# A change to a kernel

A Trainium2 kernel in Tile for eight cores. Each change is traced through the code before it is run; then its result is given, and at the end why.

## The inputs

From the reference program:

~~~python
D_MODEL = 2048
BATCH = 1
SEQ = 512
DEPTH = 1
CTX_LEN = 256
GRID_W = 64
EPS = 1e-6
MIX_W = D_MODEL
HY_W = D_MODEL // 4
MLA_HEADS = 8
MLA_DN = 128
MLA_DR = 64
MLA_DV = 128
MLA_W = MLA_HEADS * MLA_DV
Q_RANK = D_MODEL // 4
KV_RANK = D_MODEL // 8
POOL_W = D_MODEL // 4
POOL_WINDOWS = (2, 4, 8, 16)
N_POOL_GROUPS = len(POOL_WINDOWS)
POOL_GROUP = POOL_W // N_POOL_GROUPS
SHORT_CONV = 3
FILTER_EMB = 33
FILTER_BANDS = (FILTER_EMB - 1) // 2
FILTER_HIDDEN = 64
DECAY_TARGET = 1e-2
FAST_DECAY = 0.3
SLOW_DECAY = 1.5
ROPE_BASE = 10000.0
Q_BLOCK = 128
ATTN_SCALE = (MLA_DN + MLA_DR) ** -0.5
OFF_HY = 0
OFF_HY_G = OFF_HY + 3 * HY_W
OFF_Q = OFF_HY_G + HY_W
OFF_KV = OFF_Q + Q_RANK
OFF_KR = OFF_KV + KV_RANK
OFF_MLA_G = OFF_KR + MLA_DR
OFF_POOL = OFF_MLA_G + MLA_W
OFF_POOL_G = OFF_POOL + POOL_W
N_IN = OFF_POOL_G + POOL_W
kernel_name = "hybrid_hyena_mla_pool_prefix_dit"
~~~

The reference program's inputs, by name, type and shape, before any split over the cores:

~~~text
x: bfloat16 [1, 512, 2048]
c: bfloat16 [1, 2048]
ctx: bfloat16 [1, 256, 2048]
c_ctx: bfloat16 [2048]
norm_g: bfloat16 [1, 2048]
w_ada: bfloat16 [1, 2048, 6144]
b_ada: bfloat16 [1, 6144]
w_in: bfloat16 [1, 2048, 4928]
hy_conv_w: bfloat16 [1, 3, 1536]
hy_conv_b: bfloat16 [1, 1536]
hf_w1: bfloat16 [1, 33, 64]
hf_b1: bfloat16 [1, 64]
hf_freq: bfloat16 [1, 64]
hf_w2: bfloat16 [1, 64, 64]
hf_b2: bfloat16 [1, 64]
hf_w3: bfloat16 [1, 64, 2048]
hy_bias: bfloat16 [1, 2, 512]
q_norm_g: bfloat16 [1, 512]
w_uq: bfloat16 [1, 512, 1536]
kv_norm_g: bfloat16 [1, 256]
w_ukv: bfloat16 [1, 256, 2048]
w_pool: bfloat16 [1, 4, 128, 128]
pool_scale: bfloat16 [1, 512]
w_out: bfloat16 [1, 2048, 2048]
final_norm_g: bfloat16 [2048]
~~~

## The kernel

This version passes the check below. Parts that the changes do not touch are left out, as marked.

~~~python
import math
import numpy as np
import ml_dtypes
from concourse import mybir
import concourse.bass as bass
from concourse.masks import make_identity
BF = mybir.dt.bfloat16
F32 = mybir.dt.float32
F32R = mybir.dt.float32r
ALU = mybir.AluOpType
ACT = mybir.ActivationFunctionType
AX = mybir.AxisListType
# ... lines 13 to 32 left out
def _consts():
# ... lines 34 to 38 left out
    dft = np.stack([tiles(np.cos(ang)), tiles(np.sin(ang))], axis=1).astype(bf)
    phi = np.pi * (n + 0.5) / 1024
    ph = np.stack([np.cos(phi), np.sin(phi), -np.sin(phi)], 0).reshape(3, 4, 128).transpose(2, 0, 1)
    ph = np.ascontiguousarray(ph).astype(np.float32)
# ... lines 43 to 67 left out
    krt = np.zeros((8, 96, 64), np.float32)
    krt[:, 64:, :32] = 1.0
    for r in range(8):
        krt[r, :64, :32] = c[64 * r:64 * r + 64]
        krt[r, :64, 32:] = s[64 * r:64 * r + 64]
    sel = np.zeros((4, 96), np.float32)
    sel[0:2, 0:64] = 1.0
    sel[2:4, 64:96] = 1.0
    return dict(dft=dft, ph=ph, feats=feats, decay=decay, band=band, cs_q=cs_q, krt=krt, sel=sel)
class Mem:
# ... lines 78 to 82 left out
    def tile(self, shape, dt, name):
        n = mybir.dt.size(dt)
        for d in shape[1:]:
            n *= d
        n = -(-n // self.UNIT)
        best, off = None, 0
        while off + n <= self.LIMIT:
            late, hit = 0, None
            for u in range(off, off + n):
                f = self.freed[u]
                if f is None:
                    hit = u
                    break
                late = max(late, f)
            if hit is not None:
                off = hit + 1
                continue
            if best is None or late < best[0]:
                best = (late, off)
                if late == 0:
                    break
            off += 1 if n < 64 else 16
        assert best, (name, n * self.UNIT)
        off = best[1]
        self.freed[off:off + n] = [None] * n
        t = self.pool.tile(shape, dt, name=name, offset=off * self.UNIT)
        self.at[id(t)] = (off, n, t)
        return t
    def free(self, *tiles):
        self.clock += 1
        for t in tiles:
            off, n, _ = self.at.pop(id(t))
            self.freed[off:off + n] = [self.clock] * n
def kernel(tc, ins, outs):
    nc = tc.nc
    K = {k: nc.inline_tensor(v, name=f"cst_{k}") for k, v in _consts().items()}
    with nc.allow_non_contiguous_dma(reason="column slices"), \
            tc.sbuf_pool(name="sb", bufs=1) as sbp, tc.sbuf_pool(name="wk", bufs=2) as wk, \
            tc.psum_pool(name="pp", bufs=4) as pp, tc.psum_pool(name="ps2", bufs=2) as pp2:
        sb = Mem(sbp)
# ... lines 123 to 125 left out
        qall = sb.tile([128, 4, 512], F32R, name="qall")
# ... lines 127 to 129 left out
        shared = [modall[:], xall[:], kvall[:], qall[:], hpall[:]] + [m[:] for m in mlall] + [o[:] for o in oall]
        with tc.collective(replica_groups=G, shared_outs=shared, sems=14) as cc:
            with tc.manual_schedule():
                _body(tc, nc, ins, outs, K, cc, sb, wk, pp, pp2, modall, xall, kvall, qall, hpall, mlall, oall)
def _body(tc, nc, ins, outs, K, cc, sb, wk, pp, pp2, modall, xall, kvall, qall, hpall, mlall, oall):
    V, S, P, T = nc.vector, nc.scalar, nc.gpsimd, nc.tensor
# ... lines 136 to 138 left out
    pida = nc.scalar.partition_id()
    pidp = nc.gpsimd.partition_id()
    def h2v(ap):
        return ap.rearrange("p (h t) -> p h t", h=2)
    def ps(shape, dt=F32, name="ps"):
        return pp.tile(shape, dt, name=name, tag="ps")
# ... lines 145 to 149 left out
    def token(i):
        return P.memset(tok[0:1, i:i + 1], 0.0)
    W = ins["w_in"]
    wsrc = ins["w_ada"][0]
    LO, HI, ALLP = slice(0, 64), slice(64, 128), slice(0, 128)
    p64 = bass.ds(pid * 64, 64)
    bulk = []
    def pace(d, *after):
        for a in after:
            tc.add_manual_dep(d.ins, a.ins.name, SYNC, reason="paced load")
        return d
    def big(out, src, *after):
        d = nc.sync.dma_start(out=out, in_=src)
        bulk.append(d)
        pace(d, *bulk[-1 - DEPTH:-DEPTH], *after)
        return d
    def small(eng, shape, src, name, dt=BF):
        t = sb.tile(shape, dt, name=name)
        eng.dma_start(out=t[:], in_=src)
        return t
    def wcols(t, o, off, n, *after):
        big(t[:, :, o:o + n], W[0, :, bass.ds(pid * n + off, n)].rearrange("(k p) c -> p k c", p=128), *after)
    def whalf(t, off, h, *after):
        big(t[:, 8 * h:8 * h + 8], W[0, 1024 * h:1024 * h + 1024, off].rearrange("(k p) c -> p k c", p=128), *after)
    idb = sb.tile([128, 128], BF, name="idb")
    make_identity(nc, idb[:])
    onef = sb.tile([128, 128], F32, name="onef")
    V.memset(onef[:], 1.0)
    oneb = sb.tile([128, 128], BF, name="oneb")
    V.memset(oneb[:], 1.0)
    nhalf = sb.tile([128, 4], F32, name="nhalf")
    V.memset(nhalf[:], -0.5)
    idf = sb.tile([128, 128], F32, name="idf")
    V.tensor_copy(out=idf[:], in_=idb[:])
    def rsqrt(out, in_, scale, n):
# ... lines 185 to 187 left out
        V.tensor_scalar(out=tv, in0=in_, scalar1=scale, scalar2=EPS, op0=ALU.mult, op1=ALU.add)
        P.tensor_tensor(out=out, in0=tv, in1=nhalf[0:p, 0:n], op=ALU.pow)
# ... lines 190 to 192 left out
    def wload(t, o, off, n, h, *after):
        big(t[:, 8 * h:8 * h + 8, o:o + n], W[0, 1024 * h:1024 * h + 1024, bass.ds(pid * n + off, n)].rearrange("(k p) c -> p k c", p=128), *after)
    cvec = sb.tile([128, 2, 16], BF, name="cvec")
    S.dma_start(out=cvec[:, 0], in_=ins["c"][0].rearrange("(p k) -> p k", k=16))
    S.dma_start(out=cvec[:, 1], in_=ins["c_ctx"][:].rearrange("(p k) -> p k", k=16))
    own = sb.tile([96, 2048], BF, name="own")
    nc.sync.dma_start(out=own[0:64], in_=ins["x"][0, p64, :])
    wada = sb.tile([128, 16, 512], BF, name="wada")
    wads = []
    for part in range(2):
        for h in range(2):
            wad = nc.sync.dma_start(out=wada[:, 8 * h:8 * h + 8, 256 * part:256 * part + 256],
                              in_=wsrc[:, bass.ds(pid * 256 + 2048 * part, 256)].rearrange("(p k) n -> p k n", k=16)[:, 8 * h:8 * h + 8])
            wads.append(wad)
    nc.sync.dma_start(out=own[64:96], in_=ins["ctx"][0])
    wkv = sb.tile([128, 16, 320], BF, name="wkv")
    kvl = []
    for h in range(2):
        kvl.append(nc.sync.dma_start(out=wkv[:, 8 * h:8 * h + 8], in_=W[0, 1024 * h:1024 * h + 1024, 2560:2880].rearrange("(k p) c -> p k c", p=128)))
    hfw1 = small(S, [33, 64], ins["hf_w1"][0], "hfw1")
    hfw2 = small(S, [64, 64], ins["hf_w2"][0], "hfw2")
    feats = small(S, [33, 512], K["feats"][:, :], "feats", F32)
# ... lines 215 to 229 stand in the diff
    cb = ins["hy_conv_b"].rearrange("k (g c) -> k g c", c=512)
    P.dma_start(out=prmB[0:3].rearrange("k (g c) -> k g c", g=2), in_=cw[:, 0:2, bass.ds(pidp * 64, 64)])
    P.dma_start(out=prmB[3:4].rearrange("k (g c) -> k g c", g=2), in_=cb[:, 0:2, bass.ds(pidp * 64, 64)])
    P.dma_start(out=prmB[4:7, 64:128], in_=cw[:, 2, bass.ds(pidp * 64, 64)])
    P.dma_start(out=prmB[7:8, 64:128], in_=cb[:, 2, bass.ds(pidp * 64, 64)])
    P.dma_start(out=prmB[4:5, 0:64], in_=ins["pool_scale"][:, :])
    junk = sb.tile([96, 2048], BF, name="junk")
    ss_o = sb.tile([96, 1], F32, name="ss_o")
    r_o = sb.tile([96, 1], F32, name="r_o")
    ownT = sb.tile([128, 16, 64], BF, name="ownT")
    for h in range(2):
        po = ps([128, 8, 64], BF, name="po")
        for k in range(8):
            T.transpose(po[:, k], own[0:64, 128 * (8 * h + k):128 * (8 * h + k) + 128], idb[0:64, 0:64])
        V.tensor_copy(out=ownT[:, 8 * h:8 * h + 8], in_=po[:])
    ce = sb.tile([128, 2, 16], F32, name="ce")
    S.activation(out=ce[:], in_=cvec[:], func=ACT.Silu)
    S.activation(out=junk[0:64], in_=own[0:64], func=ACT.Square, accum_out=ss_o[0:64])
    cs4 = sb.tile([128, 2, 2, 16], BF, name="cs4")
    V.tensor_copy(out=cs4[:, 0], in_=ce[:])
    V.tensor_tensor(out=cs4[:, 1], in0=ce[:], in1=cs4[:, 0], op=ALU.subtract)
    w1f = sb.tile([33, 64], F32, name="w1f")
    w2f = sb.tile([64, 64], F32, name="w2f")
    V.tensor_copy(out=w1f[:], in_=hfw1[:])
    V.tensor_copy(out=w2f[:], in_=hfw2[:])
    fp = sb.tile([64, 3], F32, name="fp")
    V.tensor_copy(out=fp[:], in_=prmF[:])
# ... lines 257 to 267 stand in the diff
        V.tensor_scalar(out=a[:], in0=pin, scalar1=fp[:, bcol:bcol + 1], scalar2=fr[:, 0:1], op0=ALU.add, op1=ALU.mult)
        V.tensor_scalar(out=b[:], in0=a[:], scalar1=MAGIC, scalar2=MAGIC, op0=ALU.add, op1=ALU.subtract)
        V.tensor_tensor(out=a[:], in0=a[:], in1=b[:], op=ALU.subtract)
        S.activation(out=out, in_=a[:], func=ACT.Sin, scale=2 * math.pi)
    h1 = sb.tile([64, 512], F32, name="h1")
    h2 = sb.tile([64, 512], BF, name="h2")
    p1 = ps([64, 512], name="p1")
# ... lines 275 to 288 stand in the diff
            T.matmul(modp[:, ct], lhsT=wada[:, kk, 128 * ct:128 * ct + 128], rhs=cs4[:, :, :, kk].rearrange("p a b -> p (a b)"),
                     start=kk == 0, stop=kk == 15)
    m1 = sb.tile([128, 4, 4], F32, name="m1")
    V.tensor_copy(out=m1[:], in_=modp[:])
    m2 = sb.tile([128, 4, 2], F32, name="m2")
    V.tensor_tensor(out=m2[:], in0=m1[:, :, 0:2], in1=m1[:, :, 2:4], op=ALU.add)
    V.tensor_tensor(out=m2[:], in0=m2[:], in1=prA[:, 0:4].unsqueeze(2).to_broadcast([128, 4, 2]), op=ALU.add)
    mv = msg[:, 0:8].rearrange("p (j f) -> p j f", j=2)
    V.scalar_tensor_tensor(out=mv[:, :, 0:2], in0=m2[:, 2:4], scalar=1.0, in1=prA[:, 4:6].unsqueeze(2).to_broadcast([128, 2, 2]),
                           op0=ALU.add, op1=ALU.mult)
# ... lines 299 to 304 stand in the diff
    decay = small(P, [128, 4, 64], K["decay"][bass.ds(pidp, 1)].rearrange("a p j c -> (a p) j c"), "decay", F32)
    S.activation(out=junk[64:96], in_=own[64:96], func=ACT.Square, accum_out=ss_o[64:96])
    ctxT = sb.tile([128, 16, 32], BF, name="ctxT")
    poc = ps([128, 16, 32], BF, name="poc")
# ... lines 309 to 315 stand in the diff
    for h in range(2):
        wload(wA, 0, 0, 64, h, [sent, xsent][h])
        wload(wA, 64, 512, 64, h)
    wC = sb.tile([128, 16, 128], BF, name="wC")
    for h in range(2):
        wload(wC, 0, 2048, 64, h)
    for h in range(2):
        wload(wC, 64, 1536, 64, h)
    wukv = sb.tile([128, 2, 256], BF, name="wukv")
    big(wukv[:], ins["w_ukv"][0].rearrange("(k p) c -> p k c", p=128))
    wuq = sb.tile([128, 4, 192], BF, name="wuq")
    big(wuq[:], ins["w_uq"][0].rearrange("(p j) c -> p j c", j=4))
    dft = sb.tile([128, 2, 4, 512], BF, name="dft")
    for i in range(2):
        big(dft[:, i], K["dft"][:, i])
    wB = sb.tile([128, 16, 128], BF, name="wB")
    wcols(wB, 0, 4416, 64)
# ... lines 333 to 346 stand in the diff
    hk = sb.tile([128, 16, 96], F32, name="hk")
    hh = sb.tile([128, 16, 100], BF, name="hh")
    hl = sb.tile([128, 16, 100], BF, name="hl")
    shv = mod[:, :, 2:4]
    hh4 = hh[:, :, 96:100].rearrange("p k (a b) -> p k a b", b=2)
    V.memset(hl[:, :, 96:100], 0.0)
    pkv = ps([100, 320], name="pkv")
    def kv_scale(q):
        kq = slice(4 * q, 4 * q + 4)
        V.tensor_tensor(out=hk[:, kq, 0:64], in0=ownT[:, kq], in1=mod[:, kq, 0:1].to_broadcast([128, 4, 64]), op=ALU.mult)
        V.tensor_tensor(out=hk[:, kq, 64:96], in0=ctxT[:, kq], in1=mod[:, kq, 1:2].to_broadcast([128, 4, 32]), op=ALU.mult)
        S.copy(out=hh[:, kq, 0:96], in_=hk[:, kq])
    def kv_low(q):
        kq = slice(4 * q, 4 * q + 4)
        V.tensor_tensor(out=hl[:, kq, 0:96], in0=hk[:, kq], in1=hh[:, kq, 0:96], op=ALU.subtract)
    def kv_mm(q):
        for w, first, last in ((hh, q == 0, False), (hl, False, q == 3)):
            for k in range(4 * q, 4 * q + 4):
                T.matmul(pkv[:], lhsT=w[:, k], rhs=wkv[:, k], start=first and k == 0, stop=last and k == 15)
    kv_scale(0)
    V.tensor_copy(out=hh4[:, :, :, 0], in_=shv)
    V.tensor_tensor(out=hh4[:, :, :, 1], in0=shv, in1=hh4[:, :, :, 0], op=ALU.subtract)
    for q in range(4):
        if q < 3:
            kv_scale(q + 1)
        kv_low(q)
    S.copy(out=rbc[:].rearrange("p (r t) -> p r t", r=8), in_=modall[:, :, 8:72])
# ... lines 374 to 380 stand in the diff
    shw = sb.tile([100, 320], F32R, name="shw")
    ub = sb.tile([96, 320], F32, name="ub")
    ukv = sb.tile([96, 320], F32, name="ukv")
    ss_k = sb.tile([96, 1], F32, name="ss_k")
    r_k = sb.tile([96, 1], F32, name="r_k")
    kvr = sb.tile([96, 384], F32, name="kvr")
    kc = sb.tile([96, 2, 32], F32, name="kc")
    kss = sb.tile([96, 2, 32], F32, name="kss")
    skv = sb.tile([128, 3, 96], F32R, name="skv")
    pkb = ps([96, 320], name="pkb")
# ... lines 391 to 397 stand in the diff
            hi = xall[:, :, k, :].rearrange("p (h r) t -> p h r t", h=2)
            if eng is S:
                S.mul(out=ho, in_=hi, mul=mod[:, k, 0:1])
# ... lines 401 to 407 stand in the diff
    modulate(V, 5, 6)
    modulate(S, 7)
    modulate(V, 8, 9)
    modulate(S, 10)
    modulate(V, 11, 12)
    modulate(S, 13)
    modulate(V, 14, 15)
    bs = sb.tile([128, 4], F32, name="bs")
    def cols(w, mids={}):
        pc = pp2.tile([128, 2, 512], F32, name="pc", tag="sc")
        for k in range(16):
            if k in mids:
                mids[k]()
            T.matmul(pc[:, 0, 0:258], lhsT=w[:, k], rhs=hT[:, k, 0, 0:258], start=k == 0, stop=k == 15)
            T.matmul(pc[:, 1, 0:256], lhsT=w[:, k], rhs=hT[:, k, 1, 0:256], start=k == 0, stop=k == 15)
        return pc
    def bsum(i, pc):
        V.tensor_reduce(out=bs[:, i:i + 1], in_=pc[:, 0, 256:258], axis=AX.X, op=ALU.add)
    def silu_gate(pc, p, i, name, dt, tanh=False):
        t = sb.tile([128, 512], F32, name=name + "_u")
        V.tensor_tensor(out=h2v(t[p]), in0=pc[p, :, 0:256], in1=rb2[p], op=ALU.mult)
        g = sb.tile([128, 512], dt, name=name)
        if tanh:
            V.tensor_scalar(out=t[p], in0=t[p], scalar1=bs[p, i:i + 1], scalar2=0.5, op0=ALU.add, op1=ALU.mult)
            th = sb.tile([128, 512], F32, name=name + "_t")
            S.activation(out=th[p], in_=t[p], func=ACT.Tanh)
            V.scalar_tensor_tensor(out=g[p], in0=th[p], scalar=1.0, in1=t[p], op0=ALU.add, op1=ALU.mult)
            sb.free(th)
        else:
            S.activation(out=g[p], in_=t[p], func=ACT.Silu, bias=bs[p, i:i + 1])
        sb.free(t)
        return g
    def conv_in(pc, i, p, c0, out):
        up_ = sb.tile([128, 514], F32, name=f"upad{i}")
        V.memset(up_[p, 0:1], 0.0)
        V.memset(up_[p, 513:514], 0.0)
        V.tensor_tensor(out=h2v(up_[p, 1:513]), in0=pc[p, :, 0:256], in1=rb2[p], op=ALU.mult)
        V.tensor_scalar(out=up_[p, 1:513], in0=up_[p, 1:513], scalar1=bs[p, i:i + 1], scalar2=None, op0=ALU.add)
        S.activation(out=out[p], in_=up_[p, 0:512], func=ACT.Identity, scale=prB[p, c0:c0 + 1], bias=prB[p, c0 + 3:c0 + 4])
        return up_
    def conv_tap(up_, j, p, c0, out):
        V.scalar_tensor_tensor(out=out[p], in0=up_[p, j:j + 512], scalar=prB[p, c0 + j:c0 + j + 1], in1=out[p], op0=ALU.mult, op1=ALU.add)
    kf = sb.tile([128, 4, 2, 2, 64], F32, name="kf")
    sqk = sb.tile([128, 4, 2, 2, 64], BF, name="sqk")
    ab = sb.tile([128, 4, 2, 2, 64], BF, name="ab")
    p3s = []
    def mid_a():
        for h in range(2):
            p3 = ps([128, 2, 256], name="p3")
# ... lines 457 to 463 stand in the diff
    V.tensor_tensor(out=kc[:], in0=kin, in1=krt[:, 0:32].unsqueeze(1).to_broadcast([96, 2, 32]), op=ALU.mult)
    V.tensor_tensor(out=kss[:], in0=kin, in1=krt[:, 32:64].unsqueeze(1).to_broadcast([96, 2, 32]), op=ALU.mult)
    V.tensor_tensor(out=kvr[:, 256:288], in0=kc[:, 0], in1=kss[:, 1], op=ALU.subtract)
    V.tensor_tensor(out=kvr[:, 288:320], in0=kc[:, 1], in1=kss[:, 0], op=ALU.add)
    sb.free(hk, hl, ctxT, wkv, h1, ownT)
    wq32 = sb.tile([128, 16, 64], F32, name="wq32")
    wqp = sb.tile([128, 16, 128], BF, name="wqp")
    P.tensor_tensor(out=wq32[:], in0=wC[:, :, 0:64], in1=mod[:, :, 0:1].to_broadcast([128, 16, 64]), op=ALU.mult)
    rsqrt(r_k[:], ss_k[:], 1.0 / 256, 1)
    V.tensor_copy(out=kvr[:, 320:384], in_=kvr[:, 256:320])
    def taps(h):
        js = slice(2 * h, 2 * h + 2)
        for j in range(2):
            V.tensor_tensor(out=kf[:, 2 * h + j].rearrange("p o d c -> p (o d) c"), in0=p3s[h][:, j].rearrange("p (e c) -> p e c", c=64),
                            in1=decay[:, 2 * h + j:2 * h + j + 1].to_broadcast([128, 4, 64]), op=ALU.mult)
        if h == 0:
            V.memset(kf[0:1, 0, :, 1], 0.0)
    taps(0)
    taps(1)
    V.tensor_scalar(out=kvr[:, 0:256], in0=ukv[:, 0:256], scalar1=r_k[:, 0:1], scalar2=None, op0=ALU.mult)
    pkt = ps([128, 3, 96], name="pkt")
    pn1 = ps([128, 1], name="pn1")
    def mid_c1():
        for i in range(3):
            T.transpose(pkt[:, i], kvr[:, 128 * i:128 * i + 128], idf[0:96, 0:96])
        S.copy(out=skv[:], in_=pkt[:])
        gather(kvall[:], skv[:], s_kv, "R p j f -> S p R j f")
    def mid_c2():
        for i in range(8):
# ... lines 493 to 514 stand in the diff
    V.tensor_scalar(out=dgn[:], in0=idf[:], scalar1=rn1[:, 0:1], scalar2=2.0 / 1024, op0=ALU.mult, op1=ALU.mult)
    fold = sb.tile([128, 64], F32R, name="fold")
    V.tensor_tensor(out=fold[:], in0=idf[:, 0:64], in1=idf[:, 64:128], op=ALU.add)
    sb.free(shw, ub, ukv, kvr, junk, hh, wq32, upA)
    wadag = sb.tile([128, 16, 256], BF, name="wadag")
    wuf = sb.tile([128, 4, 256], F32R, name="wuf")
    wpair = wuq[:, :, 128:192].rearrange("p j (i e) -> p j e i", e=2)
    gf = sb.tile([128, 2, 4], F32, name="gf")
    def gfb(i, *shape):
        g = gf[:, i].unsqueeze(2)
        for _ in shape[1:]:
            g = g.unsqueeze(3)
        return g.to_broadcast([128, 4] + list(shape))
    P.tensor_copy(out=gf[:, 0], in_=qng[:])
    P.tensor_scalar(out=gf[:, 1], in0=qng[:], scalar1=-1.0, scalar2=None, op0=ALU.mult)
    P.tensor_tensor(out=wuf[:, :, 0:128], in0=wuq[:, :, 0:128], in1=gfb(0, 128), op=ALU.mult)
    bsum(0, pcC)
    sgh = silu_gate(pcC, HI, 0, "sgh", BF)
    kvg = prB[:, 8:10]
    wkf = sb.tile([128, 2, 128], F32R, name="wkf")
    wvb = sb.tile([128, 2, 128], BF, name="wvb")
    for k in range(2):
        S.mul(out=wkf[:, k], in_=wukv[:, k, 0:128], mul=kvg[:, k:k + 1])
        S.mul(out=wvb[:, k], in_=wukv[:, k, 128:256], mul=kvg[:, k:k + 1])
    warm = sb.tile([128, 4], F32, name="warm")
    S.activation(out=warm[:], in_=nhalf[:], func=ACT.Exp)
    pq = ps([128, 512], name="pq")
    for k in range(16):
        T.matmul(pq[:], lhsT=wqp[:, k], rhs=xall[:, :, k, :], start=k == 0, stop=k == 15)
    sb.free(xall)
    pvx = ps([128, 4, 128], BF, name="pvx")
    for t in range(4):
        T.transpose(pvx[:, t], cvA[:, 128 * t:128 * t + 128], idb[:])
    pn = ps([128, 256], name="pn")
    T.matmul(pn[:, 128:256], lhsT=oneb[0:1], rhs=rows[:, 0:128], start=True, stop=True)
    T.matmul(pn[:, 0:128], lhsT=onef[:], rhs=dgn[:], start=True, stop=True)
    uq = sb.tile([128, 512], F32R, name="uq")
    V.tensor_tensor(out=uq[:], in0=pq[:], in1=rbc[:], op=ALU.mult)
    vx = sb.tile([128, 4, 128], BF, name="vx")
    V.tensor_copy(out=vx[:], in_=pvx[:])
    rn = sb.tile([128, 128], F32, name="rn")
    S.copy(out=rn[:], in_=pn[:, 0:128])
    hyb = sb.tile([128, 128], F32, name="hyb")
    S.mul(out=hyb[:], in_=pn[:, 128:256], mul=2.0 / 1024)
    HcHs = sb.tile([128, 2, 4, 128], F32, name="HcHs")
    ph2s = []
    def spec_mm(f):
        ph2 = ps([128, 4, 128], name="ph2")
        for cs in range(2):
            for j in range(4):
                T.matmul(ph2[:, 2 * cs:2 * cs + 2], lhsT=dft[:, cs, j, 128 * f:128 * f + 128], rhs=ab[:, j].rearrange("p a o c -> p (a o c)"),
                         start=j == 0, stop=j == 3)
        ph2s.append(ph2)
    def spec(f):
        ph2 = ph2s[f]
        tm = wk.tile([128, 2, 128], F32, name="tm")
        S.mul(out=tm[:, 0], in_=ph2[:, 0], mul=ph[:, 0, f:f + 1])
        S.mul(out=tm[:, 1], in_=ph2[:, 3], mul=ph[:, 0, f:f + 1])
        V.scalar_tensor_tensor(out=tm[:, 0], in0=ph2[:, 2], scalar=ph[:, 1, f:f + 1], in1=tm[:, 0], op0=ALU.mult, op1=ALU.add)
        V.scalar_tensor_tensor(out=tm[:, 1], in0=ph2[:, 1], scalar=ph[:, 2, f:f + 1], in1=tm[:, 1], op0=ALU.mult, op1=ALU.add)
# ... lines 575 to 583 stand in the diff
    qsent = token(2)
    ckb = sb.tile([128, 8, 2, 96], BF, name="ckb")
    P.tensor_copy(out=ckb[:], in_=kvall[:, :, 0:2, :].bitcast(F32))
    P.tensor_tensor(out=wuf[:, :, 128:192].rearrange("p j (e i) -> p j e i", e=2), in0=wpair, in1=gfb(0, 2, 32), op=ALU.mult)
    P.tensor_tensor(out=wuf[:, :, 192:224], in0=wpair[:, :, 1], in1=gfb(1, 32), op=ALU.mult)
    P.tensor_tensor(out=wuf[:, :, 224:256], in0=wpair[:, :, 0], in1=gfb(0, 32), op=ALU.mult)
    sb.free(wqp, uq, wC, cvA, wA, h2, kf, sqk, w3, decay)
    wo = sb.tile([128, 16, 256], BF, name="wo")
    for h in range(2):
        big(wadag[:, 8 * h:8 * h + 8],
            wsrc[:, bass.ds(pid * 256 + 4096, 256)].rearrange("(p k) n -> p k n", k=16)[:, 8 * h:8 * h + 8], qsent)
    wpr = sb.tile([128, 16, 128], BF, name="wpr")
    for h in range(2):
        whalf(wpr, bass.ds((pid // 2) * 128 + 3904, 128), h)
    wD = sb.tile([128, 16, 128], BF, name="wD")
    for h in range(2):
        whalf(wD, bass.ds(pid * 128 + 2880, 128), h)
    big(wo[0:64, 0:8], ins["w_out"][0, 1536:2048].rearrange("(k p) n -> p k n", p=64))
    big(wo[64:128, 0:8], ins["w_out"][0, 0:512].rearrange("(k p) n -> p k n", p=64))
    big(wo[:, 8:12], ins["w_out"][0, 512:1024].rearrange("(k p) n -> p k n", p=128))
    big(wo[:, 12:16], ins["w_out"][0, 1024:1536].rearrange("(k p) n -> p k n", p=128))
    band = sb.tile([128, 576], BF, name="band")
    big(band[:], K["band"][bass.ds(pid // 2, 1)].rearrange("a p c -> (a p) c"))
    wpl = sb.tile([128, 64], BF, name="wpl")
    nc.sync.dma_start(out=wpl[:], in_=ins["w_pool"][0, 0, :, bass.ds((pid % 2) * 64, 64)])
    xres = sb.tile([128, 4, 256], BF, name="xres")
    big(xres[:], ins["x"][0, :, bass.ds(pid * 256, 256)].rearrange("(t p) n -> p t n", p=128))
    spec_mm(1)
    spec(0)
    spec_mm(2)
    spec(1)
    Ys = [sb.tile([128, 2, 4, 128], BF, name=f"Y{o}") for o in range(2)]
    P.memset(Ys[1][:, :, :, 0:64], 0.0)
    spec_mm(3)
    spec(2)
    def forward(rhs_of):
        pf = ps([128, 2, 4, 64], name="pf")
        for cs in range(2):
            for f in range(4):
                for j in range(4):
                    T.matmul(pf[:, cs, f], lhsT=dft[:, cs, j, 128 * f:128 * f + 128], rhs=rhs_of(j), start=j == 0, stop=j == 3)
        return pf
    def product(pf, o):
        t1 = wk.tile([128, 2, 4, 64], F32, name="t1", bufs=1)
        t2 = wk.tile([128, 2, 4, 64], F32, name="t2", bufs=1)
        Y = Ys[o][:, :, :, 64:128]
        for cs in range(2):
            V.tensor_tensor(out=t1[:, cs], in0=pf[:, cs], in1=HcHs[:, 0, :, 64 * o:64 * o + 64], op=ALU.mult)
            V.tensor_tensor(out=t2[:, cs], in0=pf[:, cs], in1=HcHs[:, 1, :, 64 * o:64 * o + 64], op=ALU.mult)
        V.tensor_tensor(out=Y[:, 0], in0=t1[:, 0], in1=t2[:, 1], op=ALU.subtract)
        V.tensor_tensor(out=Y[:, 1], in0=t1[:, 1], in1=t2[:, 0], op=ALU.add)
        return Y
    pf1 = forward(lambda j: vx[:, j, 0:64])
    spec(3)
    sb.free(ab)
    knT = sb.tile([128, 768], F32R, name="knT")
    for h in range(2):
        pk = ps([128, 384], name="pk")
        for k in range(2):
            T.matmul(pk[:], lhsT=wkf[:, k], rhs=kvall[:, 4 * h:4 * h + 4, k, :], start=k == 0, stop=k == 1)
# ... lines 644 to 650 stand in the diff
        for i in range(4):
            for k in range(2):
                T.matmul(pv[:, i], lhsT=ckb[:, 4 * h + i, k], rhs=wvb[:, k], start=k == 0, stop=k == 1)
        S.copy(out=vv[:, 4 * h:4 * h + 4], in_=pv[:])
    sb.free(ckb, wvb, wukv)
    QT = sb.tile([128, 512], F32R, name="QT")
    QR = sb.tile([128, 512], F32R, name="QR")
    for i in range(2):
        pQ = ps([128, 512], name="pQ")
        for j in range(4):
            T.matmul(pQ[:], lhsT=wuf[:, j, 128 * i:128 * i + 128], rhs=qall[:, j], start=j == 0, stop=j == 3)
        if i == 0:
            S.copy(out=QT[:], in_=pQ[:])
        else:
            V.tensor_tensor(out=QR[:], in0=pQ[:], in1=csq[:], op=ALU.mult)
    prq = ps([128, 4], name="prq")
    for t in range(4):
        for j in range(4):
            T.matmul(prq[:, t:t + 1], lhsT=sqq[:, j, 128 * t:128 * t + 128], rhs=oneb[:, 0:1], start=j == 0, stop=j == 3)
    rq = sb.tile([128, 4], F32, name="rq")
    rsqrt(rq[:], prq[:], 1.0 / 512, 4)
    V.tensor_scalar(out=rq[:], in0=rq[:], scalar1=SCALE, scalar2=None, op0=ALU.mult)
    sb.free(wuq, wuf, sqq, csq)
    pz = ps([128, 4, 64], name="pz")
    for t in range(4):
        for i in range(8):
            T.matmul(pz[:, t], lhsT=dft[:, i // 4, i % 4, 128 * t:128 * t + 128], rhs=Y1[:, i // 4, i % 4], start=i == 0, stop=i == 7)
# ... lines 678 to 689 left out
        V.tensor_reduce(out=mx[:], in_=sc[:, :, 0:384], axis=AX.XY, op=ALU.max)
        nb = wk.tile([128, 1], F32, name="nb")
        V.scalar_tensor_tensor(out=nb[:], in0=mx[:], scalar=-1.0, in1=rq[:, t:t + 1], op0=ALU.mult, op1=ALU.mult)
        Pm = wk.tile([128, 768], BF, name="Pm")
        sm = wk.tile([128, 1], F32, name="sm")
        S.activation(out=Pm[:].rearrange("p (h n) -> p h n", h=2), in_=sc[:, :, 0:384], func=ACT.Exp, scale=rq[:, t:t + 1], bias=nb[:, 0:1], accum_out=sm[:])
# ... lines 696 to 699 left out
        V.reciprocal(out=rs[:], in_=d["sm"][:])
        Pn = wk.tile([128, 768], BF, name="Pn")
        V.tensor_scalar(out=Pn[:], in0=d["Pm"][:], scalar1=rs[:, 0:1], scalar2=None, op0=ALU.mult)
        d["Pn"] = Pn
    def turn_p(t, pT=None):
        pT = pT or ps([96, 8, 128], BF, name="pT")
        for r in range(8):
            T.transpose(pT[:, r], st[t]["Pn"][:, 96 * r:96 * r + 96], idb[:])
        st[t]["pT"] = pT
    def take_p(t):
        pT = st[t]["pT"]
        PT = wk.tile([96, 8, 128], BF, name="PT", bufs=4)
        V.tensor_copy(out=PT[:, 0:4], in_=pT[:, 0:4])
        S.copy(out=PT[:, 4:8], in_=pT[:, 4:8])
        st[t]["PT"] = PT
    def values(t):
        pa = ps([128, 128], name="pa")
        for r in range(8):
            T.matmul(pa[:], lhsT=vv[:, r], rhs=st[t]["PT"][:, r], start=r == 0, stop=r == 7)
        ml = wk.tile([128, 128], BF, name="ml", bufs=4)
        V.tensor_tensor(out=ml[:], in0=pa[:], in1=sgm[:, 128 * t:128 * t + 128], op=ALU.mult)
        gather(mlall[t][:], ml[:], s_ml[t], "R p f -> S p R f")
    scores(0)
    soft(0)
    V.tensor_tensor(out=z[:], in0=pz[:], in1=vx[:, :, 64:128], op=ALU.mult)
    norm_p(0)
    def mid_b():
        turn_p(0)
        scores(1)
    pcB = cols(wB, {12: mid_b})
    take_p(0)
    soft(1)
    bsum(2, pcB)
    cvB = sb.tile([128, 512], BF, name="cvB")
    upB = sb.tile([128, 514], F32, name="upB")
    ug = sb.tile([64, 512], F32, name="ug")
    tg = sb.tile([64, 512], F32, name="tg")
    sgp = sb.tile([64, 512], BF, name="sgp")
    V.tensor_tensor(out=h2v(upB[HI, 1:513]), in0=pcB[HI, :, 0:256], in1=rb2[HI], op=ALU.mult)
    V.tensor_tensor(out=h2v(ug[:]), in0=pcB[LO, :, 0:256], in1=rb2[LO], op=ALU.mult)
    V.memset(upB[HI, 0:1], 0.0)
    V.memset(upB[HI, 513:514], 0.0)
    V.tensor_scalar(out=upB[HI, 1:513], in0=upB[HI, 1:513], scalar1=bs[HI, 2:3], scalar2=None, op0=ALU.add)
    S.activation(out=cvB[HI], in_=upB[HI, 0:512], func=ACT.Identity, scale=prB[HI, 4:5], bias=prB[HI, 7:8])
    V.tensor_scalar(out=ug[:], in0=ug[:], scalar1=bs[LO, 2:3], scalar2=0.5, op0=ALU.add, op1=ALU.mult)
    S.activation(out=tg[:], in_=ug[:], func=ACT.Tanh)
    norm_p(1)
# ... lines 747 to 761 stand in the diff
    conv_tap(upB, 1, HI, 4, cvB)
# ... lines 763 to 769 stand in the diff
    gx2 = sb.tile([128, 512], F32, name="gx2")
    P.tensor_tensor(out=gx2[HI], in0=sgh[HI], in1=cvB[HI], op=ALU.mult)
    V.scalar_tensor_tensor(out=sgp[:], in0=tg[:], scalar=1.0, in1=ug[:], op0=ALU.add, op1=ALU.mult)
    for r in (8, 12, 0, 4):
        fold_gate(r, r + 4)
    norm_p(2)
# ... lines 776 to 790 stand in the diff
    sgm = sb.tile([128, 512], F32, name="sgm")
    def gate_mm(h, ks):
        n = 258 - 2 * h
        for k in ks:
            T.matmul(pcD[h][:, 0:n], lhsT=wD[:, k], rhs=hT[:, k, h, 0:n], start=k == 0, stop=k == 15)
    def gate(h):
        if h == 0:
            V.tensor_reduce(out=bs[:, 3:4], in_=pcD[0][:, 256:258], axis=AX.X, op=ALU.add)
        t = wk.tile([128, 256], F32, name="gu")
        V.tensor_tensor(out=t[:], in0=pcD[h][:, 0:256], in1=rbc[:, 256 * h:256 * h + 256], op=ALU.mult)
        V.tensor_scalar(out=t[:], in0=t[:], scalar1=bs[:, 3:4], scalar2=0.5, op0=ALU.add, op1=ALU.mult)
        th = wk.tile([128, 256], F32, name="gt_")
        S.activation(out=th[:], in_=t[:], func=ACT.Tanh)
        V.scalar_tensor_tensor(out=sgm[:, 256 * h:256 * h + 256], in0=th[:], scalar=1.0, in1=t[:], op0=ALU.add, op1=ALU.mult)
# ... lines 805 to 814 stand in the diff
        T.matmul(pd[:, lo:hi], lhsT=up[:, j], rhs=band[:, o:o + hi - lo], start=j == 0, stop=j == 3, skip_group_check=True)
    S.copy(out=dT[:], in_=pd[:])
# ... lines 817 to 845 stand in the diff
        pout.append(px)
        T.matmul(px, lhsT=idb[:], rhs=xres[:, t], start=True, stop=False, skip_group_check=True)
        for r in range(8):
            T.matmul(px, lhsT=hpall[:, r, 128 * t:128 * t + 128], rhs=wo[:, r], start=False, stop=False, skip_group_check=True)
    def out_mla(t):
        px = pout[t]
        for r in range(8):
            T.matmul(px, lhsT=mlall[t][:, r], rhs=wo[:, 8 + r], start=False, stop=r == 7, skip_group_check=True)
        om = wk.tile([128, 257], BF, name="om", bufs=4)
        sx = wk.tile([128, 1], F32, name="sx")
        jk = wk.tile([128, 256], BF, name="jk")
        S.activation(out=jk[:], in_=px, func=ACT.Square, accum_out=sx[:])
        V.tensor_tensor(out=om[:, 0:256], in0=px, in1=fg[:], op=ALU.mult)
        V.tensor_copy(out=om[:, 256:257], in_=sx[:])
        gather(oall[t][:], om[:], s_o[t], "R p f -> S p R f")
    def norm(t):
        so = wk.tile([128, 1], F32, name="so")
        V.tensor_reduce(out=so[:], in_=oall[t][:, :, 256:257], axis=AX.XY, op=ALU.add)
        sq = wk.tile([128, 1], F32, name="sq")
        S.activation(out=sq[:], in_=so[:], func=ACT.Sqrt, scale=1.0 / 2048, bias=epsb[:, 0:1])
        ro = wk.tile([128, 1], F32, name="ro", bufs=4)
        V.reciprocal(out=ro[:], in_=sq[:])
        st[t]["ro"] = ro
    def store(t):
        for h in range(1 + t // 3):
            rr = slice(0, 8) if t < 3 else slice(4 * h, 4 * h + 4)
            fo = oall[t][:, rr, 0:256]
            V.tensor_scalar(out=fo, in0=fo, scalar1=st[t]["ro"][:, 0:1], scalar2=None, op0=ALU.mult)
            dst = outs[0][0, 128 * t:128 * t + 128, :].rearrange("p (r n) -> p r n", r=8)[:, rr]
# ... lines 875 to 881 stand in the diff
    norm(0)
    store(0)
    out_mla(2)
    out_hp(3)
    norm(1)
    store(1)
    out_mla(3)
    for t in range(2, 4):
        norm(t)
        store(t)
~~~

## The check

Each version is built for the chip and then run in the instruction-level simulator with its race detector on. The run must end, and the outputs must be finite and agree with the reference within bounds. A version can fail by a data race, a semaphore race, a deadlock, NaN or inf, wrong values, a read of memory that it has not written, or a refusal by the build. The simulator fills memory that was never written with NaN and refuses most reads of bytes that still belong to an earlier tile. Tile gives a tile its slot at its first write; tiles of one tag take their slots in the order in which the code first writes them, while other ready work may be reordered; a deadlock over slots is found when the kernel is built.

## Change 1, to the kernel above

~~~diff
--- before.py
+++ after.py
@@ -215,15 +215,15 @@
     prmF = sb.tile([64, 3], BF, name="prmF")
     for i, n in enumerate(("hf_b1", "hf_freq", "hf_b2")):
         P.dma_start(out=prmF[:, i:i + 1], in_=ins[n][0].unsqueeze(1))
-    prmA = sb.tile([6, 128], BF, name="prmA")
+    prmA = sb.tile([8, 128], BF, name="prmA")
     S.dma_start(out=prmA[4:6], in_=ins["norm_g"][0].rearrange("(j p) -> j p", j=2))
-    for i in range(2):
-        S.dma_start(out=prmA[2 * i:2 * i + 2], in_=ins["b_ada"][0, bass.ds(pida * 256 + 2048 * i, 256)].rearrange("(j p) -> j p", j=2))
+    for i in range(3):
+        o = (0, 2, 6)[i]
+        S.dma_start(out=prmA[o:o + 2], in_=ins["b_ada"][0, bass.ds(pida * 256 + 2048 * i, 256)].rearrange("(j p) -> j p", j=2))
     prmB = sb.tile([10, 128], BF, name="prmB")
     V.memset(prmB[:], 0.0)
     rows = sb.tile([1, 640], BF, name="rows")
     P.dma_start(out=rows[:, 0:128].rearrange("a (o c) -> a o c", o=2), in_=ins["hy_bias"][:, :, :])
-    P.dma_start(out=rows[:, 128:384], in_=ins["b_ada"][:, bass.ds(pidp * 256 + 4096, 256)])
     P.dma_start(out=rows[:, 384:640], in_=ins["final_norm_g"][:].unsqueeze(0))
     P.dma_start(out=prmB[8:10], in_=ins["kv_norm_g"][0].rearrange("(j p) -> j p", j=2))
     cw = ins["hy_conv_w"][0].rearrange("k (g c) -> k g c", c=512)
@@ -257,11 +257,6 @@
     fr = sb.tile([64, 1], F32, name="fr")
     V.tensor_scalar(out=fr[:], in0=fp[:, 1:2], scalar1=1.0 / (2 * math.pi), scalar2=None, op0=ALU.mult)
     rsqrt(r_o[0:64], ss_o[0:64], 1.0 / 2048, 1)
-    krt = small(P, [96, 64], K["krt"][bass.ds(pidp, 1)].rearrange("a p c -> (a p) c"), "krt", F32)
-    self_ = sb.tile([100, 96], F32, name="self")
-    P.dma_start(out=self_[96:100], in_=K["sel"][:, :])
-    qng = small(P, [128, 4], ins["q_norm_g"][0].rearrange("(p j) -> p j", j=4), "qng")
-    ph = small(P, [128, 3, 4], K["ph"][:, :, :], "ph", F32)
     def sine(pin, bcol, out):
         a = wk.tile([64, 512], F32, name="sin_a", bufs=1)
         b = wk.tile([64, 512], F32, name="sin_b", bufs=1)
@@ -275,14 +270,15 @@
     T.matmul(p1[:], lhsT=w1f[:], rhs=feats[:], start=True, stop=True)
     dgo = sb.tile([64, 64], F32, name="dgo")
     V.tensor_scalar(out=dgo[:], in0=idf[0:64, 0:64], scalar1=r_o[0:64, 0:1], scalar2=None, op0=ALU.mult)
-    pA = ps([128, 6], BF, name="pA")
-    T.transpose(pA[:], prmA[:], idb[0:6, 0:6])
+    pA = ps([128, 8], BF, name="pA")
+    T.transpose(pA[:], prmA[:], idb[0:8, 0:8])
     pro = ps([128, 64], name="pro")
     T.matmul(pro[:], lhsT=onef[0:64], rhs=dgo[:], start=True, stop=True)
-    prA = sb.tile([128, 6], F32, name="prA")
+    prA = sb.tile([128, 8], F32, name="prA")
     V.tensor_copy(out=prA[:], in_=pA[:])
     msg = sb.tile([128, 72], F32, name="msg")
     V.tensor_copy(out=msg[:, 8:72], in_=pro[:])
+    sine(p1[:], 0, h1[:])
     modp = ps([128, 4, 4], name="modp")
     for ct in range(4):
         for kk in range(16):
@@ -299,6 +295,11 @@
     V.tensor_copy(out=mv[:, :, 2:4], in_=m2[:, 0:2])
     gather(modall[:], msg[:], s_mod, "R p f -> S p R f")
     sent = token(0)
+    krt = small(P, [96, 64], K["krt"][bass.ds(pidp, 1)].rearrange("a p c -> (a p) c"), "krt", F32)
+    self_ = sb.tile([100, 96], F32, name="self")
+    P.dma_start(out=self_[96:100], in_=K["sel"][:, :])
+    qng = small(P, [128, 4], ins["q_norm_g"][0].rearrange("(p j) -> p j", j=4), "qng")
+    ph = small(P, [128, 3, 4], K["ph"][:, :, :], "ph", F32)
     pace(gather(xall[:], ownT[:], s_x, "R p k f -> S p R k f"), kvl[0])
     xsent = token(3)
     w3 = small(P, [64, 4, 64], ins["hf_w3"][0].rearrange("h (e c) -> h e c", c=512)[:, :, bass.ds(pidp * 64, 64)], "w3")
@@ -309,7 +310,6 @@
     for k in range(16):
         T.transpose(poc[:, k], own[64:96, 128 * k:128 * k + 128], idb[64:96, 64:96])
     V.tensor_copy(out=ctxT[:], in_=poc[:])
-    sine(p1[:], 0, h1[:])
     rsqrt(r_o[64:96], ss_o[64:96], 1.0 / 2048, 1)
     sb.free(own)
     wA = sb.tile([128, 16, 128], BF, name="wA")
@@ -333,14 +333,14 @@
     wcols(wB, 64, 1024, 64)
     csq = sb.tile([128, 512], F32, name="csq")
     big(csq[:], K["cs_q"][:, :])
-    screp = sb.tile([128, 16, 128], BF, name="screp")
-    P.tensor_copy(out=screp[:], in_=cs4[:, 0, 0].unsqueeze(2).to_broadcast([128, 16, 128]))
+    p2 = ps([64, 512], name="p2")
     pw = ps([128, 512], name="pw")
     for i in range(NWARM):
+        if i == 3:
+            T.matmul(p2[:], lhsT=w2f[:], rhs=h1[:], start=True, stop=True)
         T.matmul(pw[:], lhsT=oneb[:], rhs=wada[:, i], start=True, stop=True)
+    sine(p2[:], 2, h2[:])
     sb.free(wada, ce, feats)
-    p2 = ps([64, 512], name="p2")
-    T.matmul(p2[:], lhsT=w2f[:], rhs=h1[:], start=True, stop=True)
     V.tensor_copy(out=mod[:].rearrange("p (r j) f -> p r (j f)", j=2), in_=modall[:, :, 0:8])
     rbc = sb.tile([128, 512], F32, name="rbc")
     hT = sb.tile([128, 16, 2, 258], BF, name="hT")
@@ -374,7 +374,6 @@
     rb2 = h2v(rbc[:])
     kv_mm(0)
     kv_mm(1)
-    sine(p2[:], 2, h2[:])
     kv_mm(2)
     kv_mm(3)
     V.tensor_copy(out=hT[:, :, 0, 256:258], in_=hh4[:, :, 0, :])
@@ -391,7 +390,6 @@
     sel = sb.tile([100, 96], F32R, name="sel")
     P.tensor_copy(out=sel[96:100], in_=self_[96:100])
     S.copy(out=shw[96:100], in_=pkv[96:100])
-    T.matmul(pkb[:], lhsT=sel[96:100], rhs=shw[96:100], start=True, stop=True, tile_position=(96, 0))
     def modulate(eng, *ks):
         for k in ks:
             ho = hT[:, k, :, 0:256].rearrange("p h (r t) -> p h r t", t=64)
@@ -401,7 +399,6 @@
             else:
                 V.tensor_scalar(out=ho, in0=hi, scalar1=mod[:, k, 0:1], scalar2=None, op0=ALU.mult)
     modulate(S, 1)
-    S.copy(out=ub[:], in_=pkb[:])
     modulate(V, 0)
     modulate(V, 2, 3)
     modulate(S, 4)
@@ -457,7 +454,10 @@
             for j in range(2):
                 T.matmul(p3[:, j], lhsT=h2[:, 128 * (2 * h + j):128 * (2 * h + j) + 128], rhs=w3[:].rearrange("p e c -> p (e c)"), start=True, stop=True)
             p3s.append(p3)
-    pcA = cols(wA, {8: mid_a})
+    def mid_a0():
+        T.matmul(pkb[:], lhsT=sel[96:100], rhs=shw[96:100], start=True, stop=True, tile_position=(96, 0))
+    pcA = cols(wA, {3: mid_a0, 8: mid_a})
+    S.copy(out=ub[:], in_=pkb[:])
     V.scalar_tensor_tensor(out=ukv[:], in0=pkv[0:96], scalar=r_o[:, 0:1], in1=ub[:], op0=ALU.mult, op1=ALU.add)
     S.activation(out=junk[0:96, 0:256], in_=ukv[:, 0:256], func=ACT.Square, accum_out=ss_k[:])
     kin = ukv[:, 256:320].rearrange("p (i e) -> p e i", e=2)
@@ -493,22 +493,23 @@
             T.matmul(pn1[:], lhsT=sqk[:, i // 2, i % 2].rearrange("p o c -> p (o c)"), rhs=oneb[:, 0:1], start=i == 0, stop=i == 7)
     pB = ps([128, 10], BF, name="pB")
     T.transpose(pB[:], prmB[:], idb[0:10, 0:10])
+    S.copy(out=wqp[:, :, 0:64], in_=wq32[:])
+    pcC = cols(wC, {3: mid_c1})
     prB = sb.tile([128, 10], F32, name="prB")
     V.tensor_copy(out=prB[:], in_=pB[:])
     bsum(1, pcA)
     cvA = sb.tile([128, 512], BF, name="cvA")
-    S.copy(out=wqp[:, :, 0:64], in_=wq32[:])
     upA = conv_in(pcA, 1, ALLP, 0, cvA)
     for j in range(4):
         S.activation(out=sqk[:, j].rearrange("p d o c -> p o d c"), in_=kf[:, j], func=ACT.Square)
     V.tensor_tensor(out=wqp[:, :, 64:128], in0=wq32[:], in1=wqp[:, :, 0:64], op=ALU.subtract)
     conv_tap(upA, 1, ALLP, 0, cvA)
     conv_tap(upA, 2, ALLP, 0, cvA)
-    pcC = cols(wC, {3: mid_c1, 12: mid_c2})
     for h in range(2):
         js = slice(2 * h, 2 * h + 2)
         P.tensor_tensor(out=ab[:, js, 0], in0=kf[:, js, :, 0], in1=kf[:, js, :, 1], op=ALU.add)
         P.tensor_tensor(out=ab[:, js, 1], in0=kf[:, js, :, 0], in1=kf[:, js, :, 1], op=ALU.subtract)
+    mid_c2()
     rn1 = sb.tile([128, 1], F32, name="rn1")
     rsqrt(rn1[:], pn1[:], 1.0, 1)
     dgn = sb.tile([128, 128], F32, name="dgn")
@@ -575,9 +576,9 @@
         E = P if f < 2 else V
         V.tensor_tensor(out=HcHs[:, :, f], in0=tm[:], in1=rn[:].unsqueeze(1).to_broadcast([128, 2, 128]), op=ALU.mult)
         E.tensor_tensor(out=HcHs[:, 0, f], in0=HcHs[:, 0, f], in1=hyb[:], op=ALU.add)
-    spec_mm(0)
     pqs = ps([64, 512], name="pqs")
     T.matmul(pqs[:], lhsT=fold[:], rhs=uq[:], start=True, stop=True)
+    spec_mm(0)
     uqT = sb.tile([64, 512], F32R, name="uqT")
     V.tensor_scalar(out=uqT[:], in0=pqs[:], scalar1=bs[0:64, 0:1], scalar2=None, op0=ALU.add)
     gather(qall[:], uqT[:], s_q, "R (q j) f -> S (R q) j f", sizes={"j": 4})
@@ -644,7 +645,8 @@
         S.copy(out=knT[:, 384 * h:384 * h + 384], in_=pk[:])
     Y1 = product(pf1, 0)
     sqq = sb.tile([128, 4, 512], BF, name="sqq")
-    S.activation(out=sqq[:], in_=qall[:].bitcast(F32), func=ACT.Square)
+    S.activation(out=sqq[:, 0:2], in_=qall[:, 0:2].bitcast(F32), func=ACT.Square)
+    P.tensor_tensor(out=sqq[:, 2:4], in0=qall[:, 2:4].bitcast(F32), in1=qall[:, 2:4].bitcast(F32), op=ALU.mult)
     vv = sb.tile([96, 8, 128], BF, name="vv")
     for h in range(2):
         pv = ps([96, 4, 128], name="pv")
@@ -747,15 +749,23 @@
     pf2 = forward(lambda j: z[:, j])
     gt = sb.tile([128, 256], F32, name="gt")
     fg = sb.tile([128, 256], F32, name="fg")
-    pg = ps([128, 256], name="pg")
-    for kk in range(16):
-        T.matmul(pg[:], lhsT=screp[:, kk], rhs=wadag[:, kk], start=kk == 0, stop=False)
-    T.matmul(pg[:], lhsT=oneb[0:1], rhs=rows[:, 128:384], start=False, stop=True)
-    S.copy(out=gt[:], in_=pg[:])
+    pgc = ps([128, 2], name="pgc")
+    for ct in range(2):
+        for kk in range(16):
+            T.matmul(pgc[:, ct:ct + 1], lhsT=wadag[:, kk, 128 * ct:128 * ct + 128], rhs=cs4[:, 0, 0, kk:kk + 1], start=kk == 0, stop=kk == 15)
+    gc = sb.tile([128, 2], F32, name="gc")
+    V.tensor_tensor(out=gc[:], in0=pgc[:], in1=prA[:, 6:8], op=ALU.add)
+    dgg = sb.tile([128, 2, 128], F32, name="dgg")
+    for ct in range(2):
+        V.tensor_scalar(out=dgg[:, ct], in0=idf[:], scalar1=gc[:, ct:ct + 1], scalar2=None, op0=ALU.mult)
     pfg = ps([128, 256], name="pfg")
     T.matmul(pfg[:], lhsT=oneb[0:1], rhs=rows[:, 384:640], start=True, stop=True)
     S.copy(out=fg[:], in_=pfg[:])
-    sb.free(screp, wadag, cs4)
+    sb.free(wadag, cs4)
+    def spread_gate():
+        pg = ps([128, 256], name="pg")
+        T.matmul(pg[:], lhsT=onef[:], rhs=dgg[:].rearrange("p a b -> p (a b)"), start=True, stop=True)
+        S.copy(out=gt[:], in_=pg[:])
     def fold_gate(r0, r1):
         P.tensor_tensor(out=wo[:, r0:r1], in0=wo[:, r0:r1], in1=gt[:].unsqueeze(1).to_broadcast([128, r1 - r0, 256]), op=ALU.mult)
     product(pf2, 1)
@@ -763,7 +773,15 @@
     def mid_p():
         turn_p(1)
         scores(2)
-    pcp = cols(wpr, {2: mid_p})
+        spread_gate()
+    hp = sb.tile([128, 512], BF, name="hp")
+    pys = []
+    def mid_py():
+        py = ps([128, 512], name="py")
+        for i in range(8):
+            T.matmul(py[:], lhsT=Ys[1][:, i // 4, i % 4], rhs=dft[:, i // 4, i % 4], start=i == 0, stop=i == 7)
+        pys.append(py)
+    pcp = cols(wpr, {2: mid_p, 11: mid_py})
     take_p(1)
     soft(2)
     conv_tap(upB, 2, HI, 4, cvB)
@@ -776,15 +794,7 @@
     upT = sb.tile([128, 512], BF, name="upT")
     V.tensor_tensor(out=h2v(upT[:]), in0=pcp[:, :, 0:256], in1=rb2, op=ALU.mult)
     sb.free(wB, upB, ug, tg)
-    hp = sb.tile([128, 512], BF, name="hp")
-    py = ps([128, 512], name="py")
-    for i in range(8):
-        T.matmul(py[:], lhsT=Ys[1][:, i // 4, i % 4], rhs=dft[:, i // 4, i % 4], start=i == 0, stop=i == 7)
     put = ps([128, 4, 128], BF, name="put")
-    pT2 = ps([96, 8, 128], BF, name="pT")
-    pd = ps([128, 512], name="pd")
-    pT3 = ps([96, 8, 128], BF, name="pT")
-    ppl = ps([64, 512], name="ppl")
     up = sb.tile([128, 4, 128], BF, name="up")
     dT = sb.tile([128, 512], BF, name="dT")
     pcD = [pp2.tile([128, 2, 512], F32, name="pcD", tag="sc")[:, 0]]
@@ -805,10 +815,11 @@
     for t in range(4):
         T.transpose(put[:, t], upT[:, 128 * t:128 * t + 128], idb[:])
     S.copy(out=up[:], in_=put[:])
-    V.tensor_tensor(out=hp[HI], in0=py[HI], in1=gx2[HI], op=ALU.mult)
-    turn_p(2, pT2)
+    V.tensor_tensor(out=hp[HI], in0=pys[0][HI], in1=gx2[HI], op=ALU.mult)
+    turn_p(2)
     scores(3)
     gate_mm(0, range(0, 1))
+    pd = ps([128, 512], name="pd")
     for j in range(4):
         lo, hi = max(128 * j - 8, 0), min(128 * j + 136, 512)
         o = 144 * j + lo - (128 * j - 8)
@@ -817,29 +828,27 @@
     take_p(2)
     gate_mm(0, range(1, 8))
     soft(3)
+    ppl = ps([64, 512], name="ppl")
     T.matmul(ppl[:], lhsT=wpl[:], rhs=dT[:], start=True, stop=True)
     V.scalar_tensor_tensor(out=hp[LO], in0=ppl[:], scalar=prB[LO, 4:5], in1=sgp[:], op0=ALU.mult, op1=ALU.mult)
     for h in range(2):
         gather(hpall[:, :, 256 * h:256 * h + 256], hp[:, 256 * h:256 * h + 256], s_hp[h], "R p f -> S p R f")
     gate_mm(0, range(8, 16))
+    gate(0)
     norm_p(3)
     pcD.append(ps([128, 512], name="pcD1"))
     gate_mm(1, range(0, 8))
-    gate(0)
-    turn_p(3, pT3)
+    values(0)
+    values(1)
     gate_mm(1, range(8, 12))
-    values(0)
+    turn_p(3)
     take_p(3)
     gate_mm(1, range(12, 16))
-    values(1)
     gate(1)
-    values(2)
-    values(3)
-    sb.free(wpr, upT)
-    sb.free(wD, hT)
+    sb.free(wpr, upT, wD, hT)
     pout = []
     def out_hp(t):
-        if t < 2:
+        if t >= 2:
             px = ps([128, 256], name="pout")[:]
         else:
             px = pp2.tile([128, 2, 512], F32, name="pout", tag="sc")[:, 0, 0:256]
@@ -875,7 +884,9 @@
             (nc.sync if h == 0 else S).dma_start(out=dst, in_=fo)
     S.activation(out=warm[:], in_=onef[:, 0:4], func=ACT.Sqrt)
     out_hp(0)
+    values(2)
     out_mla(0)
+    values(3)
     out_hp(1)
     out_mla(1)
     out_hp(2)
~~~

### Trace

1. Hunks in order.
 - `prmA` grows to 8 rows, with a third `b_ada` load into rows 6:8. The load of `rows[:, 128:384]` goes.
 - The `krt`, `self_`, `qng` and `ph` loads move behind the `msg` gather.
 - `pA` and `prA` become 8 wide, and `sine(p1)` moves before `modp`.
 - `screp` goes. The `p2` matmul enters the warm loop at i=3, and `sine(p2)` moves up.
 - The `pkb` matmul becomes `mid_a0` in `cols(wA)`, with the `ub` copy behind it.
 - `cols(wC)` moves ahead of the prB/cvA work, and `mid_c2` runs after it.
 - `pqs` is written before `spec_mm(0)`, and half of `sqq` moves to GpSimd.
 - The gate is computed as `pgc`, `gc`, `dgg`, `spread_gate`; `py` moves into `mid_py`.
 - The tail reorders `values`, `gate(0)`, `turn_p(3)`. `pout` 0 and 1 now use tag "sc", and 2 and 3 use "ps".

2. Are the bias rows right? With i = 0, 1, 2, o = 0, 2, 6, from offsets 256·pid + 0, 2048, 4096. Rows 4:6 still come from `norm_g`, so all 8 rows are written before `T.transpose(pA[:], prmA[:], idb[0:8, 0:8])`. Column 6+ct of `prA` holds bias 128·ct+p on partition p. The removed `rows` range had one printed reader, the old `pg` matmul, which is also removed; 0:128 and 384:640 are still loaded.

3. Do the moved constants arrive before use? `krt` is first read in `kc`, `self_[96:100]` in the `sel` copy, `qng` in `gf`, `ph` in `spec`. All four come later in the code, and the names are unchanged.

4. `sine(p1[:], 0, h1[:])`: `fp`, `fr` and `p1` are all written above. Slots of "ps" (4): p1, pA, pro, modp. pA and pro are read by V copies, p1 by the sine, and modp by `m1`. poc then reuses one. The scratch `sin_a`, `sin_b` has one buffer each, and the second sine waits for the first to end.

5. Warm loop: pw is first written at i=0 and p2 at i=3, provided NWARM exceeds 3; its value is left out. p2 reads `w2f` and `h1`, both ready. p2 is closed by `sine(p2[:], 2, h2[:])`, and pw has no reader. `h2` is read in `mid_a`. `h1` is freed well after the p2 matmul.

6. `cols(wA, {3: mid_a0, 8: mid_a})`: "ps" holds pkv, then pkb at k=3, then two p3 at k=8. That is four live tiles in four slots. Could a fifth be first written before one is released? The next is pB, behind the `ub` copy and `ukv`, which close pkb and pkv without needing pB. Neither depends on a later tensor instruction. The pkb matmul uses row tile 96 but its own bank, so the row-tile hazard that the Trainium skill's PSUM page gives for one bank does not arise. `ub` is written before `ukv` reads it.

7. `cols(wC, {3: mid_c1})`: tag "sc" has two slots, pcA and pcC. pcA is read by `bsum(1, pcA)` and `conv_in`, after the pcC matmuls but not depending on another "sc" tile. "ps" holds two p3 (closed by `taps`), pB and pkt. On ScalarE, the `wqp` copy stands before the `skv` copy. It waits for `wq32`, whose inputs wC and `mod` do not wait for tensor work here. pkt needs `kvr`, which V writes above. No cycle.

8. `mid_c2` reads `sqk`, whose four Square activations precede it in the code. pn1 follows pB and pkt, and prB's copy has already been written in the code. `prB` is written before `conv_in` reads its scale and bias. `kvr` is freed after `mid_c1`.

9. `pqs` before `spec_mm(0)`: pq, pvx, pn and pqs fill four slots. uq, vx, rn and hyb release the first three, all written earlier in the code. ph2 can follow.

10. GpSimd squares `qall[:, 2:4]`: SBUF operands only, fp32 view, bf16 result, shape [128, 2, 512]. With ScalarE on 0:2 all four j are covered before `prq`. No PSUM is involved.

11. Gate arithmetic. For ct 0 and 1, kk 0..15, `lhsT=wadag[:, kk, 128*ct:128*ct + 128]` is [128,128] and the rhs is `cs4[:, 0, 0, kk:kk + 1]`, [128,1], the same bf16 vector `screp` broadcast. Does start at ct=1 damage column 0? The Trainium skill's PSUM page says the first matmul's flag clears bits, not data, and column 0's group has ended at kk=15. `gc[p, ct]` is gate column 128·ct+p. `onef` times the diagonal `dgg` puts column sums on every partition, so pg[:, 128·ct+m] = gc[m, ct]: the wanted row. Freeing `cs4` and `wadag` comes after their last reads.

12. Is `gt` written before `fold_gate`? `spread_gate` runs in `mid_p` at k=2 of `cols(wpr)`, while the fold_gate calls stand after that `cols`. "ps" there: pf2, pgc and pfg have their readers before `cols(wpr)`; then pT, pg and, at k=11, py. The pg copy is inside `spread_gate`. `mid_py` reads `Ys[1]`, whose columns 0:64 are zeroed by P and whose 64:128 come from `product(pf2, 1)`, ahead of it on V and not waiting for pcp.

13. Tail "ps" order: put (closed by `up`), pT of block 2 (closed by `take_p(2)`), pd (by `dT`), ppl (by `hp[LO]`), pcD1, two pa, pT of block 3. py closes at `hp[HI]`. At most pcD1, pa, pa, pT are live together, and each pa closes by its own V product.

14. `values(0)` and `values(1)` read `sgm` columns 0:256, written by `gate(0)` now placed before them. `values(2)` and `values(3)` read 256:512 after `gate(1)`. `turn_p(3)` follows `norm_p(3)`.

15. pout 0 and 1 take "sc" slots after scores(3), closed by `soft(3)`, and pcD0, closed by `gate(0)`. pout 2 and 3 take "ps" after pa and pcD1. Can the cores block each other? `out_mla(0)` waits for `mlall[0]`, whose sends precede `out_hp(0)` on every core. `values(2)` precedes `out_mla(2)`, and `values(3)` precedes `out_mla(3)`. The body of `gather` is left out, but each call keeps its own semaphore argument.

16. Space: `screp` at 4096 bytes per partition goes, while `dgg` adds 1024 and `gc`, `prA` a few bytes. Growth is negative at the gate, so no sum is needed.

17. Weighing: no printed line leaves a read ahead of its write or a slot cycle. The riskiest new place is the four-slot use in `cols(wA)`, which the `ub` copy and `ukv` release. The forecast is a pass, with some doubt over left-out lines.

Verdict before the run: it passes the check (chance of passing: 86 in 100).

### Result

The version passed the check.

## Why change 1 passed

A near version read memory that it had not written, or went out of bounds:

~~~text
concourse.bass_interp.WorkerFailure: Worker process crashed during simulation: 1 (exit code 1), 2 (exit code 1), 3 (exit code 1), 4 (exit code 1), 5 (exit code 1), 6 (exit code 1), 7 (exit code 1), 8 (exit code 1)
Worker 1 raised RuntimeError: Attempt to read data for sbuf tensor sqk_491 (id: 92) accessed memory that's potentially conflicting with
- wada_152 (line 108, id: 29)
(The other workers' errors are in this exception's `raised`, and on stderr.)
~~~

From that version to this one:

~~~diff
--- before.py
+++ after.py
@@ -495,5 +495,5 @@
     T.transpose(pB[:], prmB[:], idb[0:10, 0:10])
     S.copy(out=wqp[:, :, 0:64], in_=wq32[:])
-    pcC = cols(wC, {3: mid_c1, 12: mid_c2})
+    pcC = cols(wC, {3: mid_c1})
     prB = sb.tile([128, 10], F32, name="prB")
     V.tensor_copy(out=prB[:], in_=pB[:])
@@ -510,4 +510,5 @@
         P.tensor_tensor(out=ab[:, js, 0], in0=kf[:, js, :, 0], in1=kf[:, js, :, 1], op=ALU.add)
         P.tensor_tensor(out=ab[:, js, 1], in0=kf[:, js, :, 0], in1=kf[:, js, :, 1], op=ALU.subtract)
+    mid_c2()
     rn1 = sb.tile([128, 1], F32, name="rn1")
     rsqrt(rn1[:], pn1[:], 1.0, 1)
~~~

Moving `cols(wC, ...)` ahead of the prB/cvA work also moves it ahead of the four Square activations that write `sqk`. `mid_c2` reads `sqk` in the `pn1` matmuls: `lhsT=sqk[:, i // 2, i % 2]`, i from 0 to 7. It stays correct because it is taken out of `cols` and called by `mid_c2()` after `S.activation(out=sqk[:, j]..., func=ACT.Square)` for j = 0 to 3, and before `rsqrt(rn1[:], pn1[:], 1.0, 1)`. All four writes precede the reads in the code, so Tile can order them.

The near version kept `cols(wC, {3: mid_c1, 12: mid_c2})` at the new, earlier place. There `mid_c2` runs at k=12, before any `sqk` write in the code. The message names exactly that: reading `sqk_491` "accessed memory that's potentially conflicting with" `wada_152`. `wada` was freed earlier by `sb.free(wada, ce, feats)`, so its bytes could be handed to `sqk` and still be `wada`'s at the read. The rule comes from the check and the message: for most reads, these matmuls' reads of `sqk` among them, a tile's bytes must be written under its own name before they are read. In the kernel before the change the same `cols` argument was safe, because the call stood after the Square activations.

On a chip. No chip run of this version is shown, and a pass in the simulator leaves that open.

The trace in hindsight. The forecast was right. Step 8 decided it: "whose four Square activations precede it in the code" is the line that the near version breaks. Step 16 does not establish its conclusion: `screp` was freed after the gate in the old kernel too, while no printed line frees `dgg`, and `hp` is now taken before `cols(wpr)`, so space after the gate can grow; the build and the run show that it fits. Step 17 named the four slots in `cols(wA)` as the riskiest place, whereas the near version failed at `sqk`; the pass agrees with step 6 on those slots. Step 5 rested on the left-out value of NWARM, and step 15 on the left-out body of `gather`; the passing run settles both for the simulator.

To carry over. When a block carrying callbacks is moved earlier, list for each callback every tile it reads and check that all writes of that tile still stand before it in the code, above all where an offset allocator reuses freed bytes.
